# A change to a kernel

A Trainium2 kernel in Tile for eight cores. Each change is traced through the code before it is run; then its result is given, and at the end why.

## The inputs

From the reference program:

~~~python
D_MODEL = 1024
BATCH = 1
SEQ = 256
DEPTH = 2
GRID_W = 64
CTX_LEN = 256
NA_HEADS = 8
NA_HEAD_DIM = 64
NA_WIDTH = NA_HEADS * NA_HEAD_DIM
NA_KR_MAX = 8
NA_KC = 16
SC_WIDTH = D_MODEL - NA_WIDTH
SC_CONV_W = 3
IN_WIDTH = 3 * NA_WIDTH + 3 * SC_WIDTH
CONF_CONV_W = 31
N_EXPERTS = 16
N_GROUPS = 4
EXPERTS_PER_GROUP = N_EXPERTS // N_GROUPS
TOP_K = 2
EXPERT_FF = 512
N_EVEN = (DEPTH + 1) // 2
N_ODD = DEPTH // 2
EPS = 1e-6
kernel_name = "hybrid_natten_shortconv_conformer_grouped_moe_dit"
SPLITS = [NA_WIDTH, 2 * NA_WIDTH, 3 * NA_WIDTH, 3 * NA_WIDTH + SC_WIDTH, 3 * NA_WIDTH + 2 * SC_WIDTH]
_drawn_inputs = setup_float32
def setup_float32(seed: int = 0) -> dict:
    key = jax.random.key(0)
    ks = iter(jax.random.split(key, 32))
    nrm = lambda shape, s: jax.random.normal(next(ks), shape, jnp.float32) * s
    d = D_MODEL
    return {
        "x": nrm((BATCH, SEQ, d), 1.0),
        "c": nrm((BATCH, d), 1.0),
        "ctx": nrm((BATCH, CTX_LEN, d), 1.0),
        "c_ctx": nrm((d,), 1.0),
        "norm1_g": 1.0 + nrm((DEPTH, d), 0.02),
        "norm2_g": 1.0 + nrm((DEPTH, d), 0.02),
        "w_mod": nrm((DEPTH, d, 6 * d), 0.5 * d ** -0.5),
        "b_mod": nrm((DEPTH, 6 * d), 0.02),
        "na_w_in": nrm((N_EVEN, d, IN_WIDTH), d ** -0.5),
        "na_rpb": nrm((N_EVEN, NA_HEADS, 2 * NA_KR_MAX - 1, 2 * NA_KC - 1), 0.02),
        "sc_conv_w": nrm((N_EVEN, SC_CONV_W, SC_WIDTH), SC_CONV_W ** -0.5),
        "ab_w_out": nrm((N_EVEN, d, d), d ** -0.5),
        "cf_pw1_w": nrm((N_ODD, d, 2 * d), d ** -0.5),
        "cf_pw1_b": nrm((N_ODD, 2 * d), 0.02),
        "cf_dw_w": nrm((N_ODD, CONF_CONV_W, d), CONF_CONV_W ** -0.5),
        "cf_dw_b": nrm((N_ODD, d), 0.02),
        "cf_ln_g": 1.0 + nrm((N_ODD, d), 0.02),
        "cf_ln_b": nrm((N_ODD, d), 0.02),
        "cf_pw2_w": nrm((N_ODD, d, d), d ** -0.5),
        "cf_pw2_b": nrm((N_ODD, d), 0.02),
        "router_w": nrm((d, N_EXPERTS), d ** -0.5),
        "router_b": nrm((N_EXPERTS,), 0.01),
        "moe_w1": nrm((DEPTH, N_EXPERTS, d, EXPERT_FF), d ** -0.5),
        "moe_w3": nrm((DEPTH, N_EXPERTS, d, EXPERT_FF), d ** -0.5),
        "moe_w2": nrm((DEPTH, N_EXPERTS, EXPERT_FF, d), EXPERT_FF ** -0.5),
        "final_g": 1.0 + nrm((d,), 0.02),
    }
def setup_float32(seed=0):
    import zlib
    import numpy as np
    out = dict(_drawn_inputs(seed))
    spreads = {}
    factors = {'na_rpb': 64.0,
     'cf_pw1_b': 5.407,
     'cf_ln_g': 16.992,
     'cf_ln_b': 7.218,
     'cf_pw2_b': 13.894,
     'final_g': 8.093}
    for name, (base, spread) in spreads.items():
        noise = np.random.default_rng([zlib.crc32(name.encode()), seed]).standard_normal(out[name].shape)
        drawn = base * np.exp(spread * noise) if base else spread * noise
        out[name] = __import__('jax').numpy.asarray(drawn.astype(out[name].dtype))
    for name, factor in factors.items():
        out[name] = (out[name] * factor).astype(out[name].dtype)
    return out
def setup_inputs():
    return {k: jnp.asarray(v).astype(jnp.bfloat16) for k, v in setup_float32(0).items()}
~~~

## The kernel

This version passes the check below. Parts that the changes do not touch are left out, as marked.

~~~python
import numpy as np
import ml_dtypes
import concourse.bass as bass
from concourse import mybir
from concourse.expressions import smax, smin
BF = mybir.dt.bfloat16
F32 = mybir.dt.float32
I32 = mybir.dt.int32
ALU = mybir.AluOpType
AF = mybir.ActivationFunctionType
AX = mybir.AxisListType
RG = [list(range(8))]
EPS = 1e-6
D = 1024
CAP = 128
def input_shard_spec():
    a = ("core_a", "core_b", "hbm")
    return {
        "na_rpb": (None, a, None, None),
        "sc_conv_w": (None, None, a),
        "ab_w_out": (None, None, a),
        "cf_dw_w": (None, None, a),
        "cf_dw_b": (None, a),
        "cf_pw2_w": (None, None, a),
        "cf_pw2_b": (None, a),
    }
def host_consts():
    ident = np.eye(128, dtype=np.float32)
    flip = np.zeros((128, 128), np.float32)
    for r in range(2):
        for w in range(64):
            flip[r * 64 + 63 - w, r * 64 + w] = 1.0
    upper = np.triu(np.ones((128, 128), np.float32), 1)
    ones = np.ones((128, 128), np.float32)
    cols = np.arange(64)
    start = np.clip(cols - 8, 0, 48)
    valid = (cols[None, :] >= start[:, None]) & (cols[None, :] < start[:, None] + 16)
    valid = valid[::-1].astype(np.float32)
    v01 = np.tile(valid, (2, 4))
    vneg = (v01 - 1.0) * 30000.0
    upper = upper + 1024.0 * ident
    iota = np.tile(np.arange(128, dtype=np.float32), (128, 1))
    bf = np.concatenate([ident, flip, upper, ones, v01, vneg, iota], axis=1)
    return bf.astype(ml_dtypes.bfloat16)
def kernel(tc, ins, outs):
    nc = tc.nc
    V, S, G, T, SP = nc.vector, nc.scalar, nc.gpsimd, nc.tensor, nc.sync
    pid = nc.partition_id()
    cbf_d = nc.inline_tensor(host_consts(), name="kconst_bf")
    with tc.sbuf_pool(name="sb", bufs=1) as p, tc.psum_pool(name="pa", bufs=4) as pa, \
            tc.psum_pool(name="pb", bufs=2) as pb, tc.psum_pool(name="pss", bufs=2) as pss:
        def bank(pool, tag, dt=F32):
            return pool.tile([128, 512 if dt == F32 else 1024], dt, name=tag + ("f" if dt == F32 else "h"), tag=tag)
        def A4(dt=F32):
            return bank(pa, "a", dt)
        def B2(dt=F32):
            return bank(pb, "b", dt)
        def SM(dt=F32):
            return bank(pss, "s", dt)
        shared = {"abR": "R1", "pay4R": "R1", "pay8R": "R1", "sq": "sq", "sq4": "sq", "sq5": "sq", "sq8": "sq",
                  "pay5R": "payR", "tg": "PT", "gcs": "rbc", "us": "sgm", "early_a": "w1_1", "early_b": "w3_1", "early_c": "w2_1"}
        def sb(shape, dt, name):
            base = name[2:] if name[:2] in ("M0", "M1", "O0", "O1") and name[2:] != "x1" else name
            return p.tile(shape, dt, name=name, tag=shared.get(base, base))
        def wait_for(dma, inst):
            tc.add_manual_dep(dma.ins, inst.ins.name, mybir.DependencyInfo(mybir.DependencyClass.Sync, mybir.DependencyReason.DATA), reason="load window")
        S.preload_act_table_set("natural_log_exp_and_others")
        ea, eb, ec = (sb([128, 8192], BF, "early_" + c) for c in "abc")
        xin = ea[:, 0:4096].rearrange("p (i d) -> p i d", i=4)
        xn = ea[:, 4096:8192].rearrange("p (i d) -> p i d", i=4)
        wmB = eb[:, 0:4096].rearrange("p (k n) -> p k n", k=8)
        win = eb[:, 4096:7168].rearrange("p (k s c) -> p k s c", k=8, s=6)
        hT = ec[:, 0:4096].rearrange("p (k t) -> p k t", k=8)
        wmA = ec[:, 4096:6144].rearrange("p (k n) -> p k n", k=8)
        braw = ec[:, 6144:6656].rearrange("p (a b) -> p a b", a=2)
        bmask = ec[:, 6656:7168].rearrange("p (a b) -> p a b", a=2)
        prob = ec[:, 7168:8192].rearrange("p (a b) -> p a b", a=2)
        zer = sb([128, 512], BF, "zer")
        V.memset(zer[:], 0.0)
        ct = sb([16, 128], BF, "ct")
        kb = sb([128, 1152], BF, "kb")
        S.dma_start(out=kb[:, 0:128], in_=cbf_d[:, 0:128])
        S.dma_start(out=ct[0:8, :], in_=ins["c"].rearrange("a (k d) -> (a k) d", d=128))
        S.dma_start(out=ct[8:16, :], in_=ins["c_ctx"].rearrange("(k d) -> k d", d=128))
        SP.dma_start(out=xin[:, 0:2, :], in_=ins["x"][0].rearrange("(i p) d -> p i d", p=128))
        SP.dma_start(out=wmA, in_=ins["w_mod"][0].rearrange("(k p) n -> p k n", p=128)[:, :, bass.ds(pid * 256, 256)])
        SP.dma_start(out=xin[:, 2:4, :], in_=ins["ctx"][0].rearrange("(i p) d -> p i d", p=128))
        pr1 = sb([128, 128], BF, "pr1")
        S.dma_start(out=pr1[0:16, :], in_=ins["norm1_g"].rearrange("l (k d) -> (l k) d", d=128))
        S.dma_start(out=pr1[16:32, :], in_=ins["norm2_g"].rearrange("l (k d) -> (l k) d", d=128))
        S.dma_start(out=pr1[32:128, :], in_=ins["b_mod"].rearrange("l (k d) -> (l k) d", d=128))
        pr3 = sb([64, 128], BF, "pr3")
        V.memset(pr3[:], 0.0)
        wout = sb([128, 8, 128], BF, "wout")
        rw = sb([128, 8, 16], BF, "rw")
        rwo = sb([128, 16], BF, "rwo")
        rbr = sb([1, 16], BF, "rbr")
        dw = ins["cf_dw_w"][0]
        small = [(pr3[60:63, 64:128], ins["sc_conv_w"][0]), (pr3[28:44, 0:64], dw[0:31:2, 0:64]), (pr3[28:43, 64:128], dw[1:31:2, 0:64]),
                 (pr3[44:59, 0:64], dw[1:31:2, 64:128]), (pr3[44:60, 64:128], dw[0:31:2, 64:128]),
                 (pr3[0:8, :], ins["cf_ln_g"].rearrange("a (k d) -> (a k) d", d=128)), (pr3[8:16, :], ins["cf_ln_b"].rearrange("a (k d) -> (a k) d", d=128)),
                 (pr3[16:24, :], ins["final_g"].rearrange("(k d) -> k d", d=128)), (pr3[24:25, :], ins["cf_pw1_b"][0:1, bass.ds(pid * 128, 128)]),
                 (pr3[25:26, :], ins["cf_pw1_b"][0:1, bass.ds(pid * 128 + 1024, 128)]), (pr3[26:27, :], ins["cf_dw_b"][0:1, :]), (pr3[27:28, :], ins["cf_pw2_b"][0:1, :])]
        small += [(rwo[:], ins["router_w"][bass.ds(pid * 128, 128), :]), (rbr[:], ins["router_b"].rearrange("(a e) -> a e", a=1))]
        for o, i_ in small[0:6]:
            G.dma_start(out=o, in_=i_)
        us = sb([128, 258], BF, "us")
        G.memset(us[64:128, :], 0.0)
        uw = sb([128, 2, 288], BF, "uw")
        G.memset(uw[:], 0.0)
        mhalf = sb([128, 2], F32, "mhalf")
        G.memset(mhalf[:], -0.5)
        dgm = sb([128, 16], F32, "dgm")
        G.memset(dgm[:], 0.0)
        for j in range(4):
            G.memset(dgm[:, 5 * j:5 * j + 1], -1e30)
        def load_projections(gate):
            for s in (0, 1, 2, 4, 5, 3):
                d = SP.dma_start(out=win[:, :, s, :], in_=ins["na_w_in"][0].rearrange("(k p) n -> p k n", p=128)[:, :, bass.ds(s * 512 + pid * 64, 64)])
                wait_for(d, gate)
            SP.dma_start(out=kb[:, 128:1152], in_=cbf_d[:, 128:1152])
            rp = ins["na_rpb"][0, 0, 0, 0:1]
            for t in range(2):
                for rr in range(2):
                    r = 2 * t + rr
                    ap = bass.AP(tensor=rp.tensor, offset=(7 - r) * 31 - 48, ap=[[1, 64], [31, 4], [1, 64]])
                    SP.dma_start(out=braw[rr * 64:rr * 64 + 64, t, :].rearrange("p (a b) -> p a b", a=4), in_=ap)
            wmb = ins["w_mod"][0].rearrange("(k p) n -> p k n", p=128)
            big = [(wmB[:, h * 4:h * 4 + 4], wmb[:, h * 4:h * 4 + 4, bass.ds(pid * 512 + 2048, 512)]) for h in range(2)]
            big += [(wout[0:64], ins["ab_w_out"][0][0:512].rearrange("(k p) n -> p k n", p=64)), (wout[64:128], ins["ab_w_out"][0][512:1024].rearrange("(k p) n -> p k n", p=64))]
            for o, i_ in big:
                SP.dma_start(out=o, in_=i_)
            SP.dma_start(out=rw[:], in_=ins["router_w"].rearrange("(k p) e -> p k e", p=128))
        moe_w = {}
        def weight(nm, l):
            if (nm, l) not in moe_w:
                moe_w[nm, l] = sb([128, 2, 4, 1024] if nm == "w2" else [128, 2, 8, 512], BF, f"{nm}_{l}")
            return moe_w[nm, l]
        wmC = sb([128, 8, 768], BF, "wmC")
        pw1 = sb([128, 8, 256], BF, "pw1")
        pw2 = sb([128, 8, 128], BF, "pw2")
        def ex(name, l, e):
            t = ins[name][l]
            return t[bass.ds(pid + 8 * e, 1)].rearrange("a r n -> (a r) n").rearrange("(k p) n -> p k n", p=128)
        def up_chunk(l, e, hf, j):
            sn = ("w1", "w3")[j]
            nm = "moe_" + sn
            return lambda: SP.dma_start(out=weight(sn, l)[:, e, :, hf * 256:hf * 256 + 256], in_=ex(nm, l, e)[:, :, hf * 256:hf * 256 + 256])
        def dn_chunk(l, e, n):
            return lambda: SP.dma_start(out=weight("w2", l)[:, e, :, n * 512:n * 512 + 512], in_=ex("moe_w2", l, e)[:, :, n * 512:n * 512 + 512])
        def moe_chunks(l):
            return [up_chunk(l, e, hf, j) for e in range(2) for hf in range(2) for j in range(2)] + [dn_chunk(l, e, n) for e in range(2) for n in range(2)]
        wm1 = ins["w_mod"][1].rearrange("(k p) n -> p k n", p=128)
        pwv = ins["cf_pw1_w"][0].rearrange("(k p) n -> p k n", p=128)
        c_mod1 = lambda: SP.dma_start(out=wmC[:, :, 0:256], in_=wm1[:, :, bass.ds(pid * 256, 256)])
        c_mod2 = [(lambda h: lambda: SP.dma_start(out=wmC[:, h * 4:h * 4 + 4, 256:768], in_=wm1[:, h * 4:h * 4 + 4, bass.ds(pid * 512 + 2048, 512)]))(h) for h in range(2)]
        c_pw1 = [(lambda h: lambda: SP.dma_start(out=pw1[:, :, h * 128:h * 128 + 128], in_=pwv[:, :, bass.ds(pid * 128 + h * 1024, 128)]))(h) for h in (1, 0)]
        c_pw2 = lambda: SP.dma_start(out=pw2[:], in_=ins["cf_pw2_w"][0].rearrange("(k p) n -> p k n", p=128))
        m0, m1c = moe_chunks(0), moe_chunks(1)
        plan = [m0[0:2], m0[2:4], m0[4:12] + [c_mod1] + c_pw1, [], c_mod2 + [c_pw2] + m1c[0:2], m1c[2:4], m1c[4:5], m1c[5:], []]
        def window(i, inst):
            for f in plan[i]:
                d = f()
                if inst is not None:
                    wait_for(d, inst)
        ident = kb[:, 0:128]
        flip = kb[:, 128:256]
        upper = kb[:, 256:384]
# ... lines 169 to 172 left out
        kf = sb([128, 128], F32, "kf")
        V.tensor_copy(kf[:], ident)
        identf = kf[:]
        id2 = sb([128, 64], BF, "id2")
        V.tensor_tensor(id2[:], ident[:, 0:64], ident[:, 64:128], op=ALU.add)
        epst = sb([128, 1], F32, "epst")
        V.memset(epst[:], EPS)
        def exchange(pairs, pattern, mode, stream=None):
            with tc.collective(replica_groups=RG, shared_outs=[d for d, _ in pairs], sems=len(pairs), stream=stream) as cc:
                incs = [cc.remote_dma_broadcast_einops(d, s_, remote_sem=sem, **{mode: pattern}) for (d, s_), sem in zip(pairs, cc.sems)]
                for (d, _), sem, inc in zip(pairs, cc.sems, incs):
                    cc.wait_inc(sem, inc, acquire=[d])
        def allgather(*pairs, stream=None):
            exchange(pairs, "R p f -> S p R f", "repeat", stream)
        def alltoall(*pairs):
            exchange(pairs, "R p S f -> S p R f", "rearrange")
        gates, hooks = {}, {}
        def follow(inst, prev):
            tc.add_manual_dep(inst.ins, prev.ins.name, mybir.DependencyInfo(mybir.DependencyClass.NoSync, mybir.DependencyReason.SCHED_ONLY), reason="issue order")
            return inst
        def table(name, after):
            follow(S.preload_act_table_set(name), after)
        LNEXP, SILU = "natural_log_exp_and_others", "silu_and_others"
        def rstd_of(ss, n, name, scale=1.0 / D):
            ln = sb([128, n], F32, name + "_ln")
            S.activation(ln[:], ss, AF.Ln, bias=epst[:], scale=scale)
            rs = sb([128, n], F32, name + "_rs")
            hooks["exp"] = S.activation(rs[:], ln[:], AF.Exp, scale=-0.5)
            return rs
        def warm(n, prev, dst, cols=512):
            for _ in range(n):
                m = T.matmul(dst[:, 0:cols], zer[:, 0:128], zer[:, 0:cols], start=True, stop=True)
                if prev is not None:
                    follow(m, prev)
            return m
        wt = A4()
        warm(7, None, wt)
        ctp = SM(BF)
        ctt = T.transpose(ctp[:, 0:16], ct[:], ident[0:16, 0:16])
        cte = sb([128, 16], F32, "cte")
        hooks["cte"] = S.activation(cte[:], ctp[:, 0:16], AF.Exp, scale=-1.0)
# ... lines 214 to 217 left out
        def modmm(w, nb, v, name, c0=0, stream=None, prev=None, prevc=None):
            ps = SM()
            for b in range(nb):
                for k in range(8):
# ... lines 222 to 229 left out
            al = sb([128, 8, nb * v], F32, name + "_a")
            allgather((al[:], loc[:]), stream=stream)
            return al
        warm(3, ctt, wt)
        modA = modmm(wmA, 2, 2, "modA")
        load_projections(gates["modA"])
        for o, i_ in small[6:]:
            wait_for(G.dma_start(out=o, in_=i_), gates["modA"])
        window(0, None)
        qkx, qkc = B2(), B2()
        prp = SM(BF)
        lprp = follow(T.transpose(prp[:, 0:128], pr1[:], ident), warm(3, hooks["gemv"], qkx))
        prm = sb([128, 128], F32, "prm")
        prmc = S.copy(prm[:], prp[:, 0:128])
        def g1n(l):
            return prm[:, l * 8:l * 8 + 8]
        def g2n(l):
            return prm[:, 16 + l * 8:24 + l * 8]
        def bm(l, c):
            return prm[:, 32 + l * 48 + c * 8:40 + l * 48 + c * 8]
        ssx = sb([128, 4], F32, "ssx")
        def square(i, prev):
            if i % 2 == 0:
                q = S.activation(xn[:, i, :], xin[:, i, :], AF.Square, accum_out=ssx[:, i:i + 1])
            else:
                q = V.scalar_tensor_tensor(xn[:, i, :], xin[:, i, :], 1.0, xin[:, i, :], op0=ALU.mult, op1=ALU.mult, accum_out=ssx[:, i:i + 1])
            return follow(q, prev)
        def normx(i, prev):
            return follow(V.tensor_scalar(xn[:, i, :], xin[:, i, :], rsx[i // 2][:, i % 2:i % 2 + 1], None, op0=ALU.mult), prev)
        square(0, hooks["cte"])
        q1 = square(1, hooks["sT"])
        follow(gates["modA"], q1)
        rsx = [rstd_of(ssx[:, 0:2], 2, "rsx0")]
        q2 = square(2, hooks["exp"])
        follow(prmc, q2)
        q3 = square(3, normx(1, normx(0, gates["modA"])))
        rsx.append(rstd_of(ssx[:, 2:4], 2, "rsx1"))
        xo = sb([128, 2, 128], BF, "xo")
        mA = modA[:].rearrange("p r (b v) -> p (r b) v", v=2)
# ... lines 269 to 276 left out
        def pe(inst):
            nonlocal ordered
            if ordered is not None:
                follow(inst, ordered)
            ordered = inst
            return inst
        pst = []
        for v in range(2):
            if v == 1:
                ordered = warm(2, ordered, qkx)
            for kk in range(2):
                ps = A4(BF)
                pst.append(ps)
                for k4 in range(4):
                    for i in range(2):
                        pe(T.transpose(ps[:, (k4 * 2 + i) * 128:(k4 * 2 + i) * 128 + 128], xn[:, v * 2 + i, (kk * 4 + k4) * 128:(kk * 4 + k4) * 128 + 128], ident))
        for v in range(2):
            for kk in range(2):
                ps = pst[v * 2 + kk]
                for k4 in range(4):
                    k = kk * 4 + k4
                    if kk == 1:
                        S.activation(hT[:, k, v * 256:v * 256 + 256], ps[:, k4 * 256:k4 * 256 + 256], AF.Identity, bias=sh1[:, k, v:v + 1], scale=A1[:, k, v:v + 1])
                    else:
                        lastv = follow(V.tensor_scalar(hT[:, k, v * 256:v * 256 + 256], ps[:, k4 * 256:k4 * 256 + 256], A1[:, k, v:v + 1], sh1[:, k, v:v + 1], op0=ALU.mult, op1=ALU.add), lastn)
        follow(V.tensor_copy(xo[:], xin[:, 0:2, bass.ds(pid * 128, 128)]), lastv)
# ... lines 303 to 311 left out
        vT = sb([128, 256], BF, "vT")
        S.copy(vT[64:128, :], qkc[64:128, 0:256])
        pr3p = SM(BF)
        lpe = pe(T.transpose(pr3p[:, 0:64], pr3[:], ident[0:64, 0:64]))
        pm3 = sb([128, 64], F32, "pm3")
        S.copy(pm3[:], pr3p[:, 0:64])
        lng, lnb, fg = pm3[:, 0:8], pm3[:, 8:16], pm3[:, 16:24]
        dsc = sb([128, 3, 64], BF, "dsc")
        for j in range(3):
            S.activation(dsc[64:128, j, :], ident[64:128, 64:128], AF.Copy, scale=pm3[64:128, 60 + j:61 + j])
        follow(V.tensor_tensor(bmask, braw, v01.unsqueeze(1).to_broadcast([128, 2, 256]), op=ALU.mult), kx)
        V.tensor_tensor(bmask, bmask, vneg.unsqueeze(1).to_broadcast([128, 2, 256]), op=ALU.add)
        scs, nms = [], []
        for t in range(2):
            sc = B2()
            scs.append(sc)
            T.matmul(sc[:, 0:256], flip, bmask[:, t, :], start=True, stop=False)
            T.matmul(sc[:, 0:256], qT[:, t * 128:t * 128 + 128], kT[:, 0:256], start=False, stop=True)
            T.matmul(sc[:, 256:512], qT[:, t * 128:t * 128 + 128], kT[:, 256:512], start=True, stop=True)
        for t in range(2):
            nm = sb([128, 1], F32, f"nm{t}")
            nms.append(nm)
            lastmax = V.tensor_reduce(nm[:], scs[t][:], axis=AX.X, op=ALU.max, negate=True)
        rsums = []
        for t in range(2):
# ... lines 337 to 345 left out
        gcs = sb([128, 256], F32, "gcs")
        S.copy(gcs[64:128, :], gh[0:64, 0:256])
        gbs = sb([128, 256], F32, "gbs")
        S.copy(gbs[64:128, :], gbp[64:128, 0:256])
        S.copy(vT[0:64, :], gbp[0:64, 0:256])
        vps = A4(BF)
        for i in range(2):
            T.transpose(vps[:, i * 128:i * 128 + 128], vT[:, i * 128:i * 128 + 128], ident)
        vv = sb([128, 2, 2, 64], BF, "vv")
        S.copy(vv[:].rearrange("p a b c -> p (a b c)"), vps[:, 0:256])
        PT = sb([128, 4, 256], BF, "PT")
        def normalise(t):
            V.reciprocal(rsums[t][:], rsums[t][:])
            V.tensor_scalar(prob[:, t], prob[:, t], rsums[t][:], None, op0=ALU.mult)
            pt = A4(BF)
            for kt in range(4):
                last = T.transpose(pt[:, kt * 128:kt * 128 + 128], prob[:, t, kt * 128:kt * 128 + 128], ident)
            return pt, last
        pts = [normalise(0)]
        V.tensor_tensor(us[64:128, 1:257], gh[64:128, 0:256], gcs[64:128, :], op=ALU.mult)
        cap3 = SM()
        for j in range(3):
            T.matmul(cap3[64:128, 0:256], dsc[64:128, j, :], us[64:128, j:j + 256], start=(j == 0), stop=(j == 2))
# ... lines 369 to 373 left out
        for t in range(2):
            aps = SM()
            for kt in range(4):
                lpv = T.matmul(aps[0:64, 0:128], vv[:, kt % 2, kt // 2, :], PT[:, kt, t * 128:t * 128 + 128], start=(kt == 0), stop=(kt == 3))
            p1 = S.copy(ab[t][0:64, :], aps[0:64, 0:128])
        abR = sb([128, 2, 8, 128], BF, "abR")
        allgather((abR[:, 0], ab[0][:]), (abR[:, 1], ab[1][:]))
        modB = modmm(wmB, 4, 1, "modB", stream="mod", prev=lpv)
        window(1, gates["modB"])
        xres = sb([128, 256], F32, "xres")
        xop = SM(BF)
        for i in range(2):
            T.transpose(xop[:, i * 128:i * 128 + 128], xo[:, i, :], ident)
        V.tensor_copy(xres[:], xop[:, 0:256])
        def biased(m, l, c, name):
            t = sb([128, 8], F32, name)
            V.tensor_tensor(t[:], m, bm(l, c), op=ALU.add)
            return t
        def own(t, name, prev=None):
            o = sb([128, 1], F32, name)
            c = V.tensor_copy(o[:], t[:, bass.ds(pid, 1)])
            if prev is not None:
                follow(c, prev)
            return o
        def scaled(m, l, c, g, name):
            t = biased(m, l, c, name)
            V.scalar_tensor_tensor(t[:], t[:], 1.0, g, op0=ALU.add, op1=ALU.mult)
            return t
        rwf = sb([128, 16], F32, "rwf")
        follow(V.tensor_copy(rwf[:], rwo[:]), p2)
        rbp = SM()
        T.matmul(rbp[:, 0:16], onesb[0:1, :], rbr[:], start=True, stop=True)
        rb = sb([128, 16], F32, "rb")
# ... lines 407 to 410 left out
        def layer_consts(l, m, prev=None):
            n = f"L{l}"
            d = dict()
            def seq(inst):
                if d.get("last") is not None:
                    follow(inst, d["last"])
                d["last"] = inst
            d["last"] = prev
            def bias(c, nm):
                t = sb([128, 8], F32, nm)
                seq(V.tensor_tensor(t[:], m[:, (c - 2) * 8:(c - 2) * 8 + 8], bm(l, c), op=ALU.add))
                return t
            def pick(t, nm):
                o = sb([128, 1], F32, nm)
                seq(V.tensor_copy(o[:], t[:, bass.ds(pid, 1)]))
                return o
# ... lines 427 to 435 left out
            shh = sb([128, 8], BF, n + "shh")
            seq(V.tensor_copy(shh[:], d["sh2"][:]))
            def token_bias(prev_pe, prev_v):
                cp = SM()
                for k in range(8):
                    mm = T.matmul(cp[:, 0:16], shh[:, k:k + 1].to_broadcast([128, 128]), rw[:, k, :], start=(k == 0), stop=(k == 7))
                    if prev_pe is not None:
                        follow(mm, prev_pe)
                ctok = sb([128, 16], F32, n + "ctok")
                c = V.tensor_copy(ctok[:], cp[:, 0:16])
                if prev_v is not None:
                    follow(c, prev_v)
                d["ctok"], d["gate"] = ctok, c
            d["token_bias"] = token_bias
            return d
        dj = sb([128, 32, 64], BF, "dj")
        def diagonals(a, b, prev):
            for j in range(a, b):
                follow(V.tensor_scalar(dj[:, j, :], id2[:], pm3[:, 28 + j:29 + j], None, op0=ALU.mult), prev)
        def out_stage(l, yps, res, d, win_i):
            n = f"O{l}"
            x1 = sb([128, 256], F32, n + "x1")
            xa = sb([128, 256], BF, n + "xa")
            sq = sb([128, 256], BF, n + "sq")
            for t in range(2):
                c = slice(t * 128, t * 128 + 128)
                V.scalar_tensor_tensor(x1[:, c], yps[t], d["g1o"][:], res[:, c], op0=ALU.mult, op1=ALU.add)
                S.activation(sq[:, c], x1[:, c], AF.Square)
                V.tensor_scalar(xa[:, c], x1[:, c], d["A2o"][:], None, op0=ALU.mult)
            lp = SM()
            for i in range(2):
                T.matmul(lp[:, i * 17:i * 17 + 16], x1[:, i * 128:i * 128 + 128], d["arw"][:], start=True, stop=True)
                T.matmul(lp[:, i * 17 + 16:i * 17 + 17], sq[:, i * 128:i * 128 + 128], onesb[:, 0:1], start=True, stop=True)
            st = sb([128, 34], F32, n + "st")
            stc = V.tensor_copy(st[:], lp[:, 0:34])
            tp = SM(BF)
            for i in range(2):
                ltr = T.transpose(tp[:, i * 128:i * 128 + 128], xa[:, i * 128:i * 128 + 128], ident)
            d["token_bias"](ltr, stc)
            d["ltr"] = ltr
            pay = sb([128, 256], BF, n + "pay")
            rdy = S.copy(pay[:], tp[:, 0:256])
            stR = sb([128, 8, 34], F32, n + "stR")
            payR = sb([128, 8, 256], BF, n + "payR")
            allgather((stR[:], st[:]), (payR[:], pay[:]))
            window(win_i, d["gate"])
            return x1, payR, stR
        def moe(l, payR, stR, d, res, win_i, mid=None):
            n = f"M{l}"
            first = A4()
            warm(16 if l == 0 else 24, d["ltr"], first)
            red = sb([128, 2, 17], F32, n + "red")
            V.reduce_sum(red[:].rearrange("p a b -> p (a b)"), stR[:].rearrange("p r f -> p f r"), axis=AX.X)
            rs = rstd_of(red[:, :, 16], 2, n + "rs")
            lg = sb([128, 2, 16], F32, n + "lg")
            for i in range(2):
                V.scalar_tensor_tensor(lg[:, i], red[:, i, 0:16], rs[:, i:i + 1], d["ctok"][:], op0=ALU.mult, op1=ALU.add)
            sc = sb([128, 2, 16], F32, n + "sc")
            table(SILU, S.activation(sc[:], lg[:], AF.Exp, scale=-1.0))
            V.tensor_scalar(sc[:], sc[:], 1e30, 1.0, op0=ALU.min, op1=ALU.add)
            V.reciprocal(sc[:], sc[:])
            sel = sb([128, 2, 16], F32, n + "sel")
            V.tensor_tensor(sel[:], sc[:], rb[:].unsqueeze(1).to_broadcast([128, 2, 16]), op=ALU.add)
            P = sb([128, 2, 4, 4, 4], F32, n + "P")
            for i in range(2):
                V.tensor_tensor(P[:, i], sc[:, i].rearrange("p (g e) -> p g e", g=4).unsqueeze(2).to_broadcast([128, 4, 4, 4]), rbx[:], op=ALU.add)
            V.tensor_tensor(P[:].rearrange("p i g a b -> p (i g a) b"), P[:].rearrange("p i g a b -> p (i g a) b"),
                            sel[:].rearrange("p i e -> p (i e)").unsqueeze(2).to_broadcast([128, 32, 4]), op=ALU.add)
            rm = sb([128, 2, 16], F32, n + "rm")
            V.reduce_max(rm[:].rearrange("p i e -> p (i e)"), P[:].rearrange("p i g a b -> p (i g a) b"), axis=AX.X)
            gm = sb([128, 2], F32, n + "gm")
            V.reduce_max(gm[:], rm[:], axis=AX.X)
            mask = sb([128, 2, 16], F32, n + "mask")
            V.tensor_tensor(mask[:], rm[:], gm[:].unsqueeze(2).to_broadcast([128, 2, 16]), op=ALU.is_ge)
            mko = sb([128, 2, 2], BF, n + "mko")
            V.tensor_copy(mko[:].unsqueeze(3), mask[:].rearrange("p i (h r) -> p i h r", h=2)[:, :, :, bass.ds(pid, 1)])
            mkb = sb([128, 2, 16], BF, n + "mkb")
            V.tensor_copy(mkb[:], mask[:])
            pp = SM()
            T.matmul(pp[:, 0:2], upper, mko[:, 0, :], start=True, stop=True)
            T.matmul(pp[:, 2:4], upper, mko[:, 1, :], start=True, stop=False)
            T.matmul(pp[:, 2:4], onesb, mko[:, 0, :], start=False, stop=True)
            T.matmul(pp[:, 4:6], onesb, mko[:, 0, :], start=True, stop=False)
            lpp = T.matmul(pp[:, 4:6], onesb, mko[:, 1, :], start=False, stop=True)
            cp = SM()
            for i in range(2):
                lcp = follow(T.matmul(cp[:, 0:16], onesb, mkb[:, i], start=(i == 0), stop=(i == 1)), lpp)
            warm(3, lcp, first)
            ci = sb([1, 2], I32, n + "ci")
            top = sb([1, 1], I32, n + "top")
            pos = sb([128, 2, 2], F32, n + "pos")
            V.tensor_scalar(pos[:].rearrange("p i e -> p (i e)"), pp[:, 0:4], -1024.0, None, op0=ALU.add)
            sg = sb([128, 2, 2, 128], BF, n + "sg")
            lci = V.tensor_scalar(ci[:], pp[0:1, 4:6], 16.0, 128.0, op0=ALU.max, op1=ALU.min)
            ltop = follow(V.reduce_max(top[:], cp[0:1, 0:16], axis=AX.X), lci)
            def select(prev):
                for e in range(2):
                    for i in range(2):
                        follow(V.tensor_scalar(sg[:, i, e], iota, pos[:, i, e:e + 1], rs[:, i:i + 1], op0=ALU.is_equal, op1=ALU.mult), prev)
            select(ltop)
            hg = sb([128, 2, 8, 128], BF, n + "hg")
# ... lines 537 to 542 left out
            def gates(prev=None):
                ws = sb([128, 2, 16], F32, n + "ws")
                w = V.tensor_tensor(ws[:], mask[:], sc[:], op=ALU.mult)
                if prev is not None:
                    follow(w, prev)
                wsum = sb([128, 2], F32, n + "wsum")
                V.reduce_sum(wsum[:], ws[:], axis=AX.X)
                V.reciprocal(wsum[:], wsum[:])
                gt = sb([128, 2, 2], F32, n + "gt")
                V.tensor_tensor(gt[:].unsqueeze(3), ws[:].rearrange("p i (h r) -> p i h r", h=2)[:, :, :, bass.ds(pid, 1)],
                                wsum[:].unsqueeze(2).unsqueeze(3).to_broadcast([128, 2, 2, 1]), op=ALU.mult)
                return gt
            def second_pass():
                gt = gates()
                pos2 = sb([128, 2, 2], F32, n + "pos2")
                V.tensor_scalar(pos2[:], pos[:], -float(CAP), None, op0=ALU.add)
                tp2 = B2(BF)
                banks = [A4() for _ in range(3)]
                turn = iter(range(100))
                def A():
                    return banks[next(turn) % 3]
                for i in range(2):
                    for e in range(2):
                        V.tensor_scalar(sg[:, i, e], iota2, pos2[:, i, e:e + 1], rs[:, i:i + 1], op0=ALU.is_equal, op1=ALU.mult)
                        V.tensor_scalar(gs[:, i, e], iota2, pos2[:, i, e:e + 1], gt[:, i, e:e + 1], op0=ALU.is_equal, op1=ALU.mult)
                        T.transpose(tp2[:, e * 256 + i * 128:e * 256 + i * 128 + 128], gs[:, i, e], ident)
                V.tensor_copy(gT[:].rearrange("p e t -> p (e t)"), tp2[:, 0:512])
                for kk in range(4):
# ... lines 571 to 577 left out
                for e in range(2):
# ... lines 579 to 589 left out
                    for f in range(4):
                        T.transpose(pt[:, f * 128:f * 128 + 128], yc[:, e, f * 128:f * 128 + 128], ident)
                    V.tensor_copy(act[:, e].rearrange("p f s -> p (f s)"), pt[:, 0:512])
                    for nn in range(2):
# ... lines 594 to 607 left out
                for r in range(8):
                    T.matmul(part[:, 0:256], ident, hg[:, :, r], start=(r == 0), stop=(r == 7))
                lres = V.scalar_tensor_tensor(res[:], part[:, 0:256], d["g2o"][:], res[:], op0=ALU.mult, op1=ALU.add)
                select(lres)
# ... lines 612 to 616 left out
            def gather(e):
                parts = [(0, 2, V), (2, 4, S), (4, 6, V), (6, 8, V)] if e == 0 else [(0, 4, V), (4, 8, S)]
                for k0, k1, eng in parts:
                    ps = first if e + k0 == 0 else A4()
                    for k in range(k0, k1):
                        for i in range(2):
                            c = (k - k0) * 128
                            lastg = T.matmul(ps[:, c:c + 128], payR[:, k, i * 128:i * 128 + 128], sg[:, i, e], start=(i == 0), stop=(i == 1))
                    if eng is V:
                        nk = k1 - k0
                        hooks["hg"] = V.tensor_tensor(hg[:, e, k0:k1], ps[:, 0:nk * 128].rearrange("p (a b) -> p a b", a=nk), d["sh2"][:, k0:k1].unsqueeze(2).to_broadcast([128, nk, 128]), op=ALU.add)
                    else:
                        for k in range(k0, k1):
                            S.activation(hg[:, e, k], ps[:, (k - k0) * 128:(k - k0) * 128 + 128], AF.Identity, bias=d["sh2"][:, k:k + 1])
# ... lines 631 to 663 left out
            gt = gates(hg0)
            gtp = B2(BF)
            for i in range(2):
                for e in range(2):
                    g_ = V.tensor_scalar(gs[:, i, e], iota, pos[:, i, e:e + 1], gt[:, i, e:e + 1], op0=ALU.is_equal, op1=ALU.mult)
                    follow(g_, hg1)
                    T.transpose(gtp[:, e * 256 + i * 128:e * 256 + i * 128 + 128], gs[:, i, e], ident)
            V.tensor_copy(gT[:].rearrange("p e t -> p (e t)"), gtp[:, 0:512])
            for e in range(2):
                for c0, c1, eng in ((0, 512, S), (512, 1024, V)) if e == 0 else ((0, 512, S), (512, 768, V), (768, 1024, S)):
                    ps = A4()
                    for f in range(4):
                        lastd = T.matmul(ps[:, 0:c1 - c0], act[:, e, f], weight("w2", l)[:, e, f, c0:c1], start=(f == 0), stop=(f == 3))
                    if eng is S:
                        S.copy(yc[:, e, c0:c1], ps[:, 0:c1 - c0])
                    else:
                        ycv = V.tensor_copy(yc[:, e, c0:c1], ps[:, 0:c1 - c0])
                        if l == 0 and e == 0:
# ... lines 682 to 684 left out
            for t in range(2):
                for kk in range(4):
# ... lines 687 to 692 left out
                    if kk % 2 == 0:
                        S.copy(o, ps[:, 0:256])
                    else:
                        rdy = V.tensor_copy(o, ps[:, 0:256])
            alltoall((a2o[0][:], a2i[0][:]), (a2o[1][:], a2i[1][:]))
            window(win_i, rdy)
            sums = [B2(), B2()]
            warm(3, lsc, sums[0])
            for t in range(2):
                for r in range(8):
                    T.matmul(sums[t][:, 0:128], ident, a2o[t][:, r, :], start=(r == 0), stop=(r == 7))
            return [sums[t][:, 0:128] for t in range(2)]
        def chan_sum(dst, src):
            for i in range(2):
                m = T.matmul(dst[:, i:i + 1], src[:, i * 128:i * 128 + 128], onesb[:, 0:1], start=True, stop=True)
            return m
        lay0 = layer_consts(0, modB[:].rearrange("p r b -> p (r b)"), p2)
        yps = [B2(), B2()]
        for t in range(2):
            for k in range(8):
                T.matmul(yps[t][:, 0:128], wout[:, k, :], abR[:, t, k, :], start=(k == 0), stop=(k == 7))
        x1, payR, stR = out_stage(0, [y[:, 0:128] for y in yps], xres[:], lay0, 2)
        c1 = {}
        def early_mod(prev):
            m = modmm(wmC, 2, 1, "modC1", stream="mod", prev=prev)
            m = m[:].rearrange("p r b -> p (r b)")
            c1["sh1b"] = biased(m[:, 0:8], 1, 0, "sh1b")
            c1["A1b"] = scaled(m[:, 8:16], 1, 1, g1n(1), "A1b")
            c1["A1bo"] = own(c1["A1b"], "A1bo")
# ... lines 722 to 727 left out
        pay4 = sb([128, 2, 128], BF, "pay4")
        sq = sb([128, 256], BF, "sq4")
        pay4R = sb([128, 2, 8, 128], BF, "pay4R")
        st4R = sb([128, 8, 2], F32, "st4R")
        lp = SM()
        for t in range(2):
            c = slice(t * 128, t * 128 + 128)
            V.scalar_tensor_tensor(x2[:, c], m0s[t], lay0["g2o"][:], x1[:, c], op0=ALU.mult, op1=ALU.add)
            V.tensor_scalar(pay4[:, t], x2[:, c], A1bo[:], None, op0=ALU.mult)
            S.activation(sq[:, c], x2[:, c], AF.Square)
            lcs = T.matmul(lp[:, t:t + 1], sq[:, c], onesb[:, 0:1], start=True, stop=True)
        st4 = sb([128, 2], F32, "st4")
        rdy4 = V.tensor_copy(st4[:], lp[:, 0:2])
        allgather((pay4R[:, 0], pay4[:, 0]), (pay4R[:, 1], pay4[:, 1]), (st4R[:], st4[:]))
        window(4, rdy4)
        sh1h = sb([128, 8], BF, "sh1h")
        V.tensor_copy(sh1h[:], sh1b[:])
        cap = SM()
        for h in range(2):
            for k in range(8):
# ... lines 748 to 750 left out
        ss4 = sb([128, 2], F32, "ss4")
        V.reduce_sum(ss4[:], st4R[:].rearrange("p r f -> p f r"), axis=AX.X)
        rs4 = rstd_of(ss4[:], 2, "rs4")
        pag = [B2() for _ in range(2)]
        def bcast(v, dst):
            for i in range(2):
                m = T.matmul(dst[:, i * 128:i * 128 + 128], v[:, i:i + 1].to_broadcast([128, 128]), identf, start=True, stop=True)
            return m
        def pw1mm(h):
            for k in range(8):
                last = T.matmul(pag[h][:, 0:256].rearrange("p (t c) -> p t c", t=2), pw1[:, k, h * 128:h * 128 + 128], pay4R[:, :, k], start=(k == 0), stop=(k == 7))
            return last
        warm(5, lcs, pag[1])
        pw1mm(1)
        bp = SM()
        bcast(rs4, bp)
        lastp = pw1mm(0)
# ... lines 768 to 774 left out
        V.scalar_tensor_tensor(uw[0:64, 0, 15:271], tg[0:64, 0], cab[0:64, 0:1], sgm[0:64], op0=ALU.add, op1=ALU.mult)
        table(LNEXP, S.copy(uw[64:128, 0, 14:270], uw[0:64, 0, 15:271]))
        V.scalar_tensor_tensor(uw[64:128, 1, 15:271], tg[64:128, 0], cab[64:128, 0:1], sgm[64:128], op0=ALU.add, op1=ALU.mult)
        lastu = V.tensor_copy(uw[0:64, 1, 14:270], uw[64:128, 1, 15:271])
        modC2 = modmm(wmC, 4, 1, "modC2", c0=256, stream="mod", prev=lastp, prevc=lastu)
        cv = B2()
        warm(3, lastp, cv)
        for j in range(16):
            for h in range(2):
                T.matmul(cv[h * 64:h * 64 + 64, 0:256], dj[:, h * 16 + j, :], uw[:, h, 2 * j:2 * j + 256], start=(j == 0), stop=(j == 15))
        vb = sb([128, 256], BF, "vb")
        V.tensor_scalar(vb[:], cv[:, 0:256], pm3[:, 26:27], None, op0=ALU.add)
        sq5 = sb([128, 256], BF, "sq5")
        S.activation(sq5[:], vb[:], AF.Square)
        lp5 = SM()
        chan_sum(lp5[:, 0:2], vb)
        yps1 = [B2(), B2()]
        warm(5, chan_sum(lp5[:, 2:4], sq5), yps1[0])
        st5 = sb([128, 4], F32, "st5")
        rdy5 = V.tensor_copy(st5[:], lp5[:, 0:4])
        st5R = sb([128, 8, 4], F32, "st5R")
        allgather((st5R[:], st5[:]))
        window(5, rdy5)
        vf = sb([128, 256], F32, "vf")
        lastvf = V.tensor_scalar(vf[:], cv[:, 0:256], pm3[:, 26:27], None, op0=ALU.add)
        x2b = sb([128, 256], F32, "x2b")
        lay1 = layer_consts(1, modC2[:].rearrange("p r b -> p (r b)"), rdy5)
        gb2 = sb([128, 1], F32, "gb2")
        follow(V.tensor_tensor(gb2[:], pm3[:, 27:28], lay1["g1o"][:], op=ALU.mult), lay1["last"])
        V.tensor_scalar(x2b[:], x2[:], gb2[:], None, op0=ALU.add)
        s5 = sb([128, 4], F32, "s5")
        V.reduce_sum(s5[:], st5R[:].rearrange("p r f -> p f r"), axis=AX.X)
        dv = sb([128, 2], F32, "dv")
        V.scalar_tensor_tensor(dv[:], s5[:, 0:2], -1.0 / D, s5[:, 0:2], op0=ALU.mult, op1=ALU.mult)
        V.tensor_tensor(dv[:], dv[:], s5[:, 2:4], op=ALU.add)
        V.tensor_scalar(dv[:], dv[:], 0.0, None, op0=ALU.max)
        nmu = sb([128, 2], F32, "nmu")
        V.tensor_scalar(nmu[:], s5[:, 0:2], -1.0 / D, None, op0=ALU.mult)
        rs5 = rstd_of(dv[:], 2, "rs5")
        table(SILU, hooks["exp"])
        bpm, bpr = SM(), SM()
        lbm = bcast(nmu, bpm)
        V.tensor_tensor(vf[:], vf[:], bpm[:, 0:256], op=ALU.add)
        warm(1, lbm, yps1[0])
        warm(9, bcast(rs5, bpr), yps1[0])
        V.tensor_tensor(vf[:], vf[:], bpr[:, 0:256], op=ALU.mult)
        pay5 = sb([128, 256], BF, "pay5")
        pay5R = sb([128, 2, 8, 128], BF, "pay5R")
        for t in range(2):
            c = slice(t * 128, t * 128 + 128)
            rdy5b = S.activation(pay5[:, c], vf[:, c], AF.Silu, bias=lnbo[:], scale=lngo[:])
        table(LNEXP, rdy5b)
        allgather((pay5R[:, 0], pay5[:, 0:128]), (pay5R[:, 1], pay5[:, 128:256]))
        window(6, rdy5b)
        for t in range(2):
            for k in range(8):
                T.matmul(yps1[t][:, 0:128], pw2[:, k, :], pay5R[:, t, k], start=(k == 0), stop=(k == 7))
        x3, payR1, stR1 = out_stage(1, [y[:, 0:128] for y in yps1], x2b[:], lay1, 7)
        m1s = moe(1, payR1, stR1, lay1, x3, 8)
        x4 = sb([128, 256], F32, "x4")
        sq8 = sb([128, 256], BF, "sq8")
        xf = sb([128, 256], BF, "xfin")
        pay8 = sb([128, 2, 128], BF, "pay8")
        pay8R = sb([128, 2, 8, 128], BF, "pay8R")
        st8R = sb([128, 8, 2], F32, "st8R")
        tp = SM(BF)
        lp8 = SM()
        for i in range(2):
            t = slice(i * 128, i * 128 + 128)
            V.scalar_tensor_tensor(x4[:, t], m1s[i], lay1["g2o"][:], x3[:, t], op0=ALU.mult, op1=ALU.add)
            S.activation(sq8[:, t], x4[:, t], AF.Square)
            V.tensor_scalar(xf[:, t], x4[:, t], fgo[:], None, op0=ALU.mult)
            T.transpose(tp[:, t], xf[:, t], ident)
            T.matmul(lp8[:, i:i + 1], sq8[:, t], onesb[:, 0:1], start=True, stop=True)
            if i == 0:
                S.copy(pay8[:, i], tp[:, t])
            else:
                V.tensor_copy(pay8[:, i], tp[:, t])
        st8 = sb([128, 2], F32, "st8")
        S.copy(st8[:], lp8[:, 0:2])
        allgather((pay8R[:, 0], pay8[:, 0]), (st8R[:], st8[:]), (pay8R[:, 1], pay8[:, 1]))
        ss8 = sb([128, 2], F32, "ss8")
        V.reduce_sum(ss8[:], st8R[:].rearrange("p r f -> p f r"), axis=AX.X)
        rs8 = rstd_of(ss8[:], 2, "rs8")
        ob = sb([128, 2, 8, 128], BF, "ob")
        for i in range(2):
            V.tensor_scalar(ob[:, i], pay8R[:, i], rs8[:, i:i + 1], None, op0=ALU.mult)
            (SP if i == 0 else S).dma_start(out=outs[0][0, i * 128:i * 128 + 128, :], in_=ob[:, i].rearrange("p a b -> p (a b)"))
~~~

## The check

Each version is built for the chip and then run in the instruction-level simulator with its race detector on. The run must end, and the outputs must be finite and agree with the reference within bounds. A version can fail by a data race, a semaphore race, a deadlock, NaN or inf, wrong values, a read of memory that it has not written, or a refusal by the build. The simulator fills memory that was never written with NaN and refuses most reads of bytes that still belong to an earlier tile. Tile gives a tile its slot at its first write; tiles of one tag take their slots in the order in which the code first writes them, while other ready work may be reordered; a deadlock over slots is found when the kernel is built.

## Change 1, to the kernel above

~~~diff
--- before.py
+++ after.py
@@ -57,7 +57,7 @@
             return bank(pb, "b", dt)
         def SM(dt=F32):
             return bank(pss, "s", dt)
-        shared = {"abR": "R1", "pay4R": "R1", "pay8R": "R1", "sq": "sq", "sq4": "sq", "sq5": "sq", "sq8": "sq",
+        shared = {"abR": "R1", "pay4R": "R1", "pay8R0": "R1", "sq": "sq", "sq4": "sq", "sq5": "sq", "sq8": "sq",
                   "pay5R": "payR", "tg": "PT", "gcs": "rbc", "us": "sgm", "early_a": "w1_1", "early_b": "w3_1", "early_c": "w2_1"}
         def sb(shape, dt, name):
             base = name[2:] if name[:2] in ("M0", "M1", "O0", "O1") and name[2:] != "x1" else name
@@ -108,8 +108,6 @@
         G.memset(us[64:128, :], 0.0)
         uw = sb([128, 2, 288], BF, "uw")
         G.memset(uw[:], 0.0)
-        mhalf = sb([128, 2], F32, "mhalf")
-        G.memset(mhalf[:], -0.5)
         dgm = sb([128, 16], F32, "dgm")
         G.memset(dgm[:], 0.0)
         for j in range(4):
@@ -483,7 +481,7 @@
         def moe(l, payR, stR, d, res, win_i, mid=None):
             n = f"M{l}"
             first = A4()
-            warm(16 if l == 0 else 24, d["ltr"], first)
+            warm(16 if l == 0 else 19, d["ltr"], first)
             red = sb([128, 2, 17], F32, n + "red")
             V.reduce_sum(red[:].rearrange("p a b -> p (a b)"), stR[:].rearrange("p r f -> p f r"), axis=AX.X)
             rs = rstd_of(red[:, :, 16], 2, n + "rs")
@@ -834,29 +832,23 @@
         x4 = sb([128, 256], F32, "x4")
         sq8 = sb([128, 256], BF, "sq8")
         xf = sb([128, 256], BF, "xfin")
-        pay8 = sb([128, 2, 128], BF, "pay8")
-        pay8R = sb([128, 2, 8, 128], BF, "pay8R")
-        st8R = sb([128, 8, 2], F32, "st8R")
-        tp = SM(BF)
-        lp8 = SM()
+        pay8 = [sb([128, 130], BF, f"pay8{t}") for t in range(2)]
+        pay8R = [sb([128, 8, 130], BF, f"pay8R{t}") for t in range(2)]
+        tp, lp8 = [SM(BF), B2(BF)], SM()
         for i in range(2):
             t = slice(i * 128, i * 128 + 128)
             V.scalar_tensor_tensor(x4[:, t], m1s[i], lay1["g2o"][:], x3[:, t], op0=ALU.mult, op1=ALU.add)
             S.activation(sq8[:, t], x4[:, t], AF.Square)
             V.tensor_scalar(xf[:, t], x4[:, t], fgo[:], None, op0=ALU.mult)
-            T.transpose(tp[:, t], xf[:, t], ident)
             T.matmul(lp8[:, i:i + 1], sq8[:, t], onesb[:, 0:1], start=True, stop=True)
-            if i == 0:
-                S.copy(pay8[:, i], tp[:, t])
-            else:
-                V.tensor_copy(pay8[:, i], tp[:, t])
-        st8 = sb([128, 2], F32, "st8")
-        S.copy(st8[:], lp8[:, 0:2])
-        allgather((pay8R[:, 0], pay8[:, 0]), (st8R[:], st8[:]), (pay8R[:, 1], pay8[:, 1]))
+            T.transpose(tp[i][:, 0:128], xf[:, t], ident)
+            S.copy(pay8[i][:, 128:130].bitcast(F32), lp8[:, i:i + 1])
+            V.tensor_copy(pay8[i][:, 0:128], tp[i][:, 0:128])
+        allgather((pay8R[0][:], pay8[0][:]), (pay8R[1][:], pay8[1][:]))
         ss8 = sb([128, 2], F32, "ss8")
-        V.reduce_sum(ss8[:], st8R[:].rearrange("p r f -> p f r"), axis=AX.X)
-        rs8 = rstd_of(ss8[:], 2, "rs8")
         ob = sb([128, 2, 8, 128], BF, "ob")
         for i in range(2):
-            V.tensor_scalar(ob[:, i], pay8R[:, i], rs8[:, i:i + 1], None, op0=ALU.mult)
+            V.reduce_sum(ss8[:, i:i + 1], pay8R[i][:, :, 128:130].bitcast(F32).rearrange("p r f -> p f r"), axis=AX.X)
+            rs8 = rstd_of(ss8[:, i:i + 1], 1, f"rs8{i}")
+            V.tensor_scalar(ob[:, i], pay8R[i][:, :, 0:128], rs8[:], None, op0=ALU.mult)
             (SP if i == 0 else S).dma_start(out=outs[0][0, i * 128:i * 128 + 128, :], in_=ob[:, i].rearrange("p a b -> p (a b)"))
~~~

### Trace

1. The hunks in order.
- `shared`: the key `"pay8R"` becomes `"pay8R0"`, still mapped to tag R1. `pay8R1` gets its own tag.
- `mhalf` and its `G.memset` are removed.
- `warm(24...)` becomes 19 for layer 1; it touches the bank `first` of tag "a".
- Tail: `pay8` becomes two [128,130] BF tiles, and `pay8R` two [128,8,130] BF tiles. `st8` and `st8R` go. `tp` becomes a list of one "s" bank and one "b" bank, and `lp8` stays an "s" bank.
- Tail: the square sums travel as fp32 in columns 128:130 of each payload. The exchange has two pairs instead of three. `rs8` is computed per token half with names `rs80` and `rs81`.

2. Names. `sb` strips a prefix only for "M0", "M1", "O0", "O1". `f"pay8{t}"` gives pay80 and pay81, and `f"pay8R{t}"` gives pay8R0 and pay8R1. Only pay8R0 is in `shared`. Does any new name collide? `rstd_of(..., f"rs8{i}")` makes `rs80_ln`, `rs80_rs`, `rs81_ln`, `rs81_rs`; no printed name matches. All are distinct tags with bufs=1.

3. Is `mhalf` read elsewhere? The printed lines contain only its allocation and memset. Some lines are left out, and a read there would be a Python NameError; the printed lines show none. `rstd_of` uses Ln and Exp with `scale=-0.5`, not `mhalf`.

4. Slot R1. Sizes per partition: abR 2*8*128*2 = 4096 bytes, pay4R 4096, old pay8R 4096, pay8R0 8*130*2 = 2080. The slot stays 4096. Its order is abR, pay4R, pay8R0. pay4R is last read by `pw1mm(0)`, long before the tail exchange, so release precedes the new first write. That first write is remote, through `shared_outs`, the same form as the old tile. Nothing holds a later dependency back into R1, so no cycle forms.

5. Space. Growth: pay8R1 +2080 bytes; pay80 and pay81 260 each against 512 earlier, +8; rs80 and rs81 four tiles of 4 bytes against two of 8. Removed: st8R 64, st8 8, mhalf 8. With padding the growth is about 2 KiB per partition. Does that overflow? Among the large tags are w1_1, w3_1, w2_1, w1_0, w3_0, w2_0 at 16384 each (98304), wmC 12288, pw1 4096, pw2 2048, payR 4096, R1 4096, dj 4096, ob 4096, hg 4096, wout 2048, kb 2304. The early tiles share the layer-1 weight tags. Names are "w1_0" and "w1_1", with no stripping. That is 141568 bytes listed; the remaining named tiles are mostly 1 KiB or less, with yc, act, a2i, a2o left out at a few KiB each. The total cannot be formed exactly, but the usable space is about 208 KiB and the listed part leaves about 70 KiB.

6. Operand alignment of the bitcast. `pay8[i][:, 128:130].bitcast(F32)` starts at byte 256 of the row and covers 4 bytes, giving [128,1] F32. Byte 256 is a multiple of 4, and a tile's slot is padded. The Trainium skill's SBUF page asks that the start be a multiple of the element size; this holds. In pay8R the row of r starts at 260*r bytes, so the fp32 is at 260*r+256, and 260 is divisible by 4. In fp32 units the step is 65 and the offset 64. Can a slice [128,8,2] with strides (1040,130,1) be bitcast? The last dim is unit-step with 2 elements, and 130 and 128 are even, so the view divides exactly to [128,8,1] with step 65. The rearrange "p r f -> p f r" gives [128,1,8] and `reduce_sum` along X yields [128,1], matching `ss8[:, i:i+1]` as a [128,1] output. The input has three dims [128,1,8] and the output two; the earlier `V.reduce_sum(ss4[:], st4R[:].rearrange("p r f -> p f r"))` has [128,2,8] to [128,2], the same form with f=2. With f=1 this reduces to [128,1].

7. Low precision: the sum is fp32 to fp32, and `S.copy` writes fp32 from fp32 PSUM into fp32 SBUF bytes, so the bits of the sum are preserved. The exchange moves BF bytes without casting: pay8 is BF and pay8R is BF. Can an fp32 word halved into bf16 look like NaN? Its low half may have any bit pattern, but a copy does no arithmetic on it. A DMA copy from bf16 to bf16 makes no cast by the DMA page. The simulator's NaN check on a DMA source would look for unwritten bytes; whether it examines bf16 values on a copy is not shown, and a low half with exponent all ones occurs with chance about 1/256 per word, 2048 words in all. The check names outputs; a data copy of raw bits is no arithmetic result.

8. Exchange shape. Pattern "R p f -> S p R f" with `repeat`. Source [128,130], destination [128,8,130]. Earlier pairs use (stR [128,8,34], st [128,34]) F32 and (payR [128,8,256], pay [128,256]) BF, both whole contiguous tiles. f=130 gives 260 bytes per run, under 512 bytes, a speed matter only; st5's run is 16 bytes. Two pairs ask for `sems=2`, used by abR, and each pair waits on its own sem. Both destinations are separate tiles and both are acquired.

9. Writers before readers of pay8. Columns 128:130 by S and 0:128 by V, disjoint, both tracked before the DMA. All 130 columns are written.

10. PSUM banks. `tp` takes SM(BF) then B2(BF), `lp8` SM. Tags: "s" 2 slots, "b" 2 slots, "a" 4; all 8 banks. The list expression creates tiles only; slots come at the first write. In loop i=0: `lp8[:,0:1]` matmul is first, then transpose into tp[0]. Both "s" slots are then held by lp8 and tp[0]; the preceding "s" tiles (pp, cp of moe 1, and left-out ones) are finished. No further SM follows.

11. The "b" tag: `m1s` is `[sums[t][:, 0:128]]`, holding both "b" slots. tp[1] is the third. Its first write is the transpose at i=1, needing a slot released. sums[0] last reads: `V.scalar_tensor_tensor(x4[:, 0:128], m1s[0], ...)` at i=0, ahead of the transpose at i=1. So sums[0]'s slot frees before tp[1] needs it. sums[0] has no later reader, and neither of its producers depends on tp[1]. If the allocator instead waits on sums[1], that is read by the x4 op at i=1, which also precedes the transpose through xf. No cycle either way.

12. Same bank, two engines: lp8 column 0 is read by S while the i=1 matmul writes lp8 column 1. Tile serializes any same-bank pair of engines within a tensor, so S.copy of column 0 precedes the i=1 matmul. Does `start=True` of column 1 hurt column 0? It clears bits, not data, and column 0 is complete. tp[0] is read by V alone; tp[1] by V alone. The transposes of BF write 128 columns, even and aligned.

13. rs8 loop. `rstd_of(ss8[:, i:i+1], 1, ...)` makes [128,1] tiles, `bias=epst` [128,1]. In the printed lines LNEXP was last loaded after pay5; inside `moe` `table(SILU, ...)` switches, and the tail uses Ln/Exp. Whether a left-out line switches back is unseen; the old tail used the same `rstd_of`, and the skill says the back end inserts a load before every activation needing one. So values hold.

14. Final op: `ob[:, i]` [128,8,128], input `pay8R[i][:, :, 0:128]` [128,8,128], scalar `rs8[:]` [128,1] F32. Shapes match. Each half's ss8 column sums its own tokens: lp8[:, i:i+1] has tokens on partitions for half i, and tp[i] has tokens on partitions too. Token pairing is right, and block r is channel block r, as before.

15. Warm 19: the matmuls write `first`, whose next real group opens with `start=True` in `gather`. Removed matmuls give no data.

16. No fault follows. The riskiest new access is the fp32 view of columns 128:130 through a bf16 exchange; the even offset, the 260-byte row and an uncast copy close it. Next is tp[1] in tag "b", closed by the x4 read of m1s[0]. The forecast is a pass, with residual doubt on the bitcast view and the unseen lines.

Verdict before the run: it passes the check (chance of passing: 85 in 100).

### Result

The version produced NaN or inf.

~~~text
concourse.bass_interp.WorkerFailure: Worker process crashed during simulation: 3 (exit code 1), 4 (exit code 1)
Worker 3 raised bass_rust.NonfiniteError: pay80_2190 has 1 nan elements, 0.006009615384615385%
(The other workers' errors are in this exception's `raised`, and on stderr.)
~~~

## Trying a fix

Step 7 raised this possibility and dismissed it. Worker 3 reports 1 nan element in pay80; the tile has 128 * 130 = 16640 bf16 elements, and 1/16640 is the printed 0.00601 percent. `S.copy(pay8[i][:, 128:130].bitcast(F32), lp8[:, i:i + 1])` stores a finite fp32 sum, but the tile and `allgather` take its two halves as bf16. The low half holds mantissa bits, which can read as exponent all ones with a nonzero fraction: a NaN. Change 1's `sb([128, 130], BF, f"pay8{t}")` set this off; pay81 and both `pay8R` tiles carry the same slip. A repair that keeps a float dtype must let no element of the exchanged dtype read as NaN or inf. Declaring payloads and destinations F32 does so in both directions and keeps the two-pair exchange; rounding the sums to bf16 would cost precision.

~~~diff
--- before.py
+++ after.py
@@ -833,6 +833,6 @@
         sq8 = sb([128, 256], BF, "sq8")
         xf = sb([128, 256], BF, "xfin")
-        pay8 = [sb([128, 130], BF, f"pay8{t}") for t in range(2)]
-        pay8R = [sb([128, 8, 130], BF, f"pay8R{t}") for t in range(2)]
+        pay8 = [sb([128, 65], F32, f"pay8{t}") for t in range(2)]
+        pay8R = [sb([128, 8, 65], F32, f"pay8R{t}") for t in range(2)]
         tp, lp8 = [SM(BF), B2(BF)], SM()
         for i in range(2):
@@ -843,12 +843,12 @@
             T.matmul(lp8[:, i:i + 1], sq8[:, t], onesb[:, 0:1], start=True, stop=True)
             T.transpose(tp[i][:, 0:128], xf[:, t], ident)
-            S.copy(pay8[i][:, 128:130].bitcast(F32), lp8[:, i:i + 1])
-            V.tensor_copy(pay8[i][:, 0:128], tp[i][:, 0:128])
+            S.copy(pay8[i][:, 64:65], lp8[:, i:i + 1])
+            V.tensor_copy(pay8[i][:, 0:64].bitcast(BF), tp[i][:, 0:128])
         allgather((pay8R[0][:], pay8[0][:]), (pay8R[1][:], pay8[1][:]))
         ss8 = sb([128, 2], F32, "ss8")
         ob = sb([128, 2, 8, 128], BF, "ob")
         for i in range(2):
-            V.reduce_sum(ss8[:, i:i + 1], pay8R[i][:, :, 128:130].bitcast(F32).rearrange("p r f -> p f r"), axis=AX.X)
+            V.reduce_sum(ss8[:, i:i + 1], pay8R[i][:, :, 64:65].rearrange("p r f -> p f r"), axis=AX.X)
             rs8 = rstd_of(ss8[:, i:i + 1], 1, f"rs8{i}")
-            V.tensor_scalar(ob[:, i], pay8R[i][:, :, 0:128], rs8[:], None, op0=ALU.mult)
+            V.tensor_scalar(ob[:, i], pay8R[i][:, :, 0:64].bitcast(BF), rs8[:], None, op0=ALU.mult)
             (SP if i == 0 else S).dma_start(out=outs[0][0, i * 128:i * 128 + 128, :], in_=ob[:, i].rearrange("p a b -> p (a b)"))
~~~

Column 64 is the finite fp32 sum. Each of columns 0:64 holds two finite bf16 values; the upper one supplies the fp32 exponent, which is therefore not all ones, so no fp32 element is NaN or inf. Sizes stay at 260 and 2080 bytes, and bytes and waits are unchanged. The new risk is the bitcast from F32 to BF on a strided [128, 8, 64] slice, which must give [128, 8, 128] with row step 130. Chance of passing: 90 in 100.

The patched version passed the check.

The run confirms that F32 payloads and receivers, viewed as bf16 for the data, pass the check. It does not show which access raised the message; the patched version was not run on a chip. The patch only quiets the check: the same bytes move in the same two pairs, and it gives up no overlap and no part of the change. No run tested its hunks singly, and the printed code shows no further place to mend.

## Why change 1 failed

The finiteness check counted all the elements of `pay80` as bf16, the dtype in which the tile is declared and in which `allgather` takes it, and not as F32, the dtype of the view through which the sum was written. This follows from the percentage in the message, which is one of 16640 bf16 elements; the message states no rule and names no instruction, and the scan likely falls at the broadcast. Before the change the sums travelled in `st8` and `st8R`, both F32, apart from the bf16 payload.

Only the checker objects: on a chip the copy is uncast, and the later `bitcast(F32)` recovers the same sum.

The trace in hindsight. Step 7 went wrong. It asked the right question, "Can an fp32 word halved into bf16 look like NaN?", and then closed with "The check names outputs; a data copy of raw bits is no arithmetic result". That assumed that the finiteness check looks only at final outputs or arithmetic results. The check does say that the outputs must be finite, but it also lists "NaN or inf" as a failure without limiting it to outputs.

Its own numbers, about 1/256 over 2048 words, give about 8 expected patterns with exponent all ones if the low bits are roughly uniform. Nearly all of those would be NaN, because 127 of 128 mantissas are nonzero, so at least one was close to certain. That made the forecast of 85 in 100 rest on a checker rule that the step itself called "not shown".

Step 16 repeated the error, taking the "uncast copy" as closing the view.

To carry over. When a change packs fp32 words into a bf16 tile through a bitcast, count how often a low half reads as a bf16 NaN or inf in the dtype in which the tile is declared and exchanged; declaring the tile fp32 and bitcasting the bf16 part keeps finite data finite.
